# A change to a kernel

A Trainium2 kernel in raw Bass. Each change is traced through the code before it is run; then its result is given, and at the end why.

## The inputs

From the reference program:

~~~python
D_MODEL = 1024
BATCH = 1
SEQ = 1024
DEPTH = 1
DEC_BATCH = 8
DEC_SEQ = 1
PAST_LEN = 8192
PAGE_SIZE = 128
GDN_HEAD_DIM = 128
GDN_WIDTH = D_MODEL // 2
GDN_HEADS = GDN_WIDTH // GDN_HEAD_DIM
GDN_CHUNK = 64
CONV_WIDTH = 4
S5_CH_PER_GROUP = 16
S5_WIDTH = D_MODEL - GDN_WIDTH
S5_GROUPS = S5_WIDTH // S5_CH_PER_GROUP
S5_STATE = 64
MIX_WIDTH = GDN_WIDTH + S5_WIDTH
QKV_WIDTH = 3 * GDN_WIDTH
IN_COLS = QKV_WIDTH + GDN_WIDTH + 2 * GDN_HEADS + S5_WIDTH
N_EXPERTS = 16
N_EXPERT_GROUPS = 4
EXPERTS_PER_GROUP = N_EXPERTS // N_EXPERT_GROUPS
TOP_K = 2
D_EXPERT = 256
NORM_EPS = 1e-6
kernel_name = 'hymba_gdn_s5_grouped_moe_step'
~~~

The reference program's inputs, by name, type and shape:

~~~text
x_prompt: float32 [1, 1024, 1024]
x_sample: float32 [8, 1, 1024]
c_prompt: float32 [1, 1024]
c_sample: float32 [8, 1024]
state_conv: float32 [1, 8, 3, 1536]
state_gdn: float32 [1, 8, 4, 128, 128]
state_s5_re: float32 [1, 8, 32, 64]
state_s5_im: float32 [1, 8, 32, 64]
norm1_g: float32 [1, 1024]
norm2_g: float32 [1, 1024]
w_ada: float32 [1, 1024, 6144]
b_ada: float32 [1, 6144]
w_in: float32 [1, 1024, 2568]
conv_w: float32 [1, 4, 1536]
a_log: float32 [1, 4]
dt_bias: float32 [1, 4]
gdn_norm_g: float32 [1, 128]
s5_lambda_re: float32 [1, 32, 64]
s5_lambda_im: float32 [1, 32, 64]
s5_log_dt: float32 [1, 32]
s5_b_re: float32 [1, 32, 64, 16]
s5_b_im: float32 [1, 32, 64, 16]
s5_c_re: float32 [1, 32, 16, 64]
s5_c_im: float32 [1, 32, 16, 64]
s5_d: float32 [1, 512]
s5_glu_w: float32 [1, 512, 512]
s5_glu_b: float32 [1, 512]
s5_norm_g: float32 [1, 512]
w_out: float32 [1, 1024, 1024]
w_router: float32 [1024, 16]
b_router: float32 [16]
w_gate: float32 [1, 16, 1024, 256]
w_up: float32 [1, 16, 1024, 256]
w_down: float32 [1, 16, 256, 1024]
final_g: float32 [1024]
~~~

## The kernel

This version passes the check below. Parts that the changes do not touch are left out, as marked.

~~~python
from contextlib import ExitStack
import concourse.bass as bass
from concourse import mybir
ALU = mybir.AluOpType
ACT = mybir.ActivationFunctionType
AX = mybir.AxisListType
F32 = mybir.dt.float32
I32 = mybir.dt.int32
U32 = mybir.dt.uint32
P = 128
D = 1024
KD = D // P
SEQ = 1024
NT = SEQ // P
DEC = 8
T = SEQ + DEC
HEADS = 4
GW = 512
QKV = 3 * GW
MQ = QKV // P
CW = 4
GROUPS = 32
# ... lines 23 to 28 stand in the diff
EPS = 1e-6
SEG = T // 3
PI2 = 6.283185307179586
class Steps:
    def __init__(self, sem, at):
        self.sem, self.at, self.n = sem, at, 0
    def did(self, ins, name=None):
        ins.then_inc(self.sem, 1)
        self.n += 1
        if name is not None:
            self.at[name] = self.n
    def wait(self, eng, name):
        eng.wait_ge(self.sem, self.at.get(name, 1))
    def drain(self, eng):
        if self.n:
            eng.wait_ge(self.sem, self.n)
def emit(nc, A, O, marks):
    ctx = ExitStack()
    def sem(name):
        return ctx.enter_context(nc.semaphore(name))
    def steps(name):
        return Steps(sem(name), marks.setdefault(name, {}))
    def dram(name, shape, dt=F32):
        return nc.dram_tensor(name, shape, dt, kind="Internal").ap()
    with ctx:
        sb = lambda name, shape, dt=F32: ctx.enter_context(nc.sbuf_tensor(name, shape, dt))
        ps = [ctx.enter_context(nc.psum_tensor(f"bank{i}", [P, 512], F32)) for i in range(8)]
        ident = sb("ident", [P, P])
        vecT = sb("vecT", [P, 117])
        modT = sb("modT", [P, 48, 9])
        hw = sb("hw", [P, KD, T + D])
        hT, wr = hw[:, :, 0:T], hw[:, :, T:T + D]
        tail = sb("tail", [P, MQ, 3 + DEC])
# ... lines 62 to 64 left out
        def bc(ap, shape, axis=2):
            return ap.unsqueeze(axis).to_broadcast(shape)
# ... lines 67 to 86 left out
        NG = 8
# ... lines 88 to 98 left out
        ROUND = 12582912.0
        mid2 = ctx.enter_context(ExitStack())
        msb = lambda name, shape, dt=F32: mid2.enter_context(nc.sbuf_tensor(name, shape, dt))
        ZO = msb("ZO", [P, 18, GW])
        Z, Og = ZO[:, 0:9, :], ZO[:, 9:18, :]
        X = ZO[:, :, :].rearrange("p i n -> p (i n)").rearrange("p (i d) -> p i d", d=D)
# ... lines 105 to 174 left out
        zland = sem("zland")
        NE = NG * (NCH + 1)
        e_d, e_out = dram("e_d", (4, 2, P, NE)), [sem("e_out0"), sem("e_out1")]
# ... lines 178 to 180 left out
        def Es_(q, part):
            return Etab[q % 2][part]
# ... lines 183 to 188 stand in the diff
        with nc.Block() as block:
            @block.sync
            def _(sp):
                def load_ada(h):
                    for k in range(KD):
                        src = w_ada[:, k, 0:2 * D].rearrange("p (n h c) -> p h n c", n=2, h=2)[:, h]
                        sp.dma_start(ada_in(h, k), src).then_inc(ada_land[h][k // 2], 16)
                sp.dma_start(crow[0:1], A["c_prompt"].rearrange("b (h c) -> b h c", h=2)).then_inc(cland, 16)
                sp.dma_start(crow[1:9], A["c_sample"].rearrange("b (h c) -> b h c", h=2)).then_inc(cland, 16)
                for n, tiles in enumerate(XG):
                    for i in tiles:
                        if i < NT:
                            sp.dma_start(X[:, i, :], A["x_prompt"][0, i * P:(i + 1) * P, :]).then_inc(x_land[n], 16)
                        else:
                            sp.dma_start(X[0:DEC, NT, :], A["x_sample"].rearrange("b o d -> (b o) d")).then_inc(x_land[n], 16)
# ... lines 204 to 721 left out
                def tt(out, x, y, op, name=None, wait=True):
                    if wait:
                        dve.drain(v)
                    dve.did(v.tensor_tensor(out, x, y, op), name)
                def ts(out, x, c1, c2, op1, op2, name=None):
                    dve.drain(v)
                    dve.did(v.tensor_scalar(out, x, c1, c2, op1, op2) if c2 is not None else v.tensor_scalar(out, x, c1, None, op1), name)
# ... lines 729 to 908 left out
                    dve.did(v.tensor_tensor(Tx[:, i + 1:BL, 0:cols], Tx[:, i + 1:BL, 0:cols], part, ALU.subtract), "T")
# ... lines 910 to 921 left out
        REGION = -(-T // P)
        BLOCKS = EXPERTS * REGION + 4
        h2_d = dram("h2_d", (T, D))
        ids_d = dram("ids_d", (BLOCKS * P, 1), I32)
# ... lines 926 to 1374 left out
        t4 = lambda name, shape: s4.enter_context(nc.sbuf_tensor(name, shape, F32))
        yy = t4("yy", [P, 4 * T + 9 * GW])
        y1T = yy[:, 0:4 * T].rearrange("p (k n) -> p k n", k=4)
        Yt = yy[:, 4 * T:4 * T + 9 * GW].rearrange("p (i n) -> p i n", i=9)
        s4a = ctx.enter_context(ExitStack())
        t4 = lambda name, shape: s4a.enter_context(nc.sbuf_tensor(name, shape, F32))
# ... lines 1381 to 1414 left out
        with nc.Block() as block:
# ... lines 1416 to 1600 left out
            def _(v):
                def tt(out, x, y, op, name=None, wait=True):
                    if wait:
                        dve.drain(v)
                    dve.did(v.tensor_tensor(out, x, y, op), name)
# ... lines 1606 to 1634 left out
                for q in range(4):
# ... lines 1636 to 1649 left out
                    for bnk in range(2):
                        part = slice(4 * bnk, 4 * bnk + 4)
                        src, turned = (ps[x + bnk][:, :].rearrange("p (g n) -> p g n", g=4) for x in (0, 2))
# ... lines 1653 to 1668 left out
                    for n in ((), (0,), (1,), (2, 3))[q]:
                        pe.wait(v, f"adaT{n}")
                        m0 = 16 + 8 * n
                        dve.did(v.tensor_tensor(modT[:, m0:m0 + 8, :], ps[7][:, 256:328].rearrange("p (m n) -> p m n", m=8),
                                                bc(vecT[:, B_ADA + m0:B_ADA + m0 + 8], [P, 8, 9]), ALU.add), f"mod{n}")
        s4a.close()
# ... lines 1675 to 1682 stand in the diff
        s6 = ctx.enter_context(ExitStack())
        t6 = lambda name, shape, dt=F32: s6.enter_context(nc.sbuf_tensor(name, shape, dt))
        H2 = t6("H2", [P, 9, D])
# ... lines 1686 to 1689 left out
        g_land = sem("glu_land")
        gpe, gact, gdve = steps("s5_pe"), steps("s5_act"), steps("s5_dve")
        def glu_sync(sp):
            sp.dma_start(glu_w, A["s5_glu_w"][0].rearrange("(k p) n -> p k n", p=P)).then_inc(g_land, 16)
            sp.dma_start(glu_b, A["s5_glu_b"][0:1, :].to_broadcast([P, GW])).then_inc(g_land, 16)
            sp.dma_start(w_out[:, :, :], A["w_out"][0].rearrange("(k p) n -> p k n", p=P)).then_inc(land6, 16)
            sp.dma_start(X2[:, 0:NT, :], A["x_prompt"][0].rearrange("(i p) d -> p i d", p=P)).then_inc(land6, 16)
            sp.dma_start(X2[0:DEC, NT, :], A["x_sample"].rearrange("b o d -> (b o) d")).then_inc(land6, 16)
# ... lines 1698 to 1813 left out
        r6 = room(small_room[:, :])
# ... lines 1815 to 1818 left out
        shift_lg = r6(P, EXPERTS)
# ... lines 1820 to 1836 stand in the diff
        cnt, before = r6(*EE), r6(P, 10, EXPERTS)
        mk, tmp = r6(*EE), r6(*EE)
        ebase = r6(P, EXPERTS)
        pair = r6(P, 36, 3)
        pmax = r6(P, 36, 2)
# ... lines 1842 to 1851 stand in the diff
        ORDER = (0, 1, 2, NT, 3, 4, 5, 6, 7)
        ROUTED, PLACE = ((0, 1, 2), (NT,), (3, 4), (5, 6), (7,)), (0, 3, 4, 6, 8)
        BESIDE = {at: ORDER[at - 1 if at != 4 else 2] for at in range(1, 9) if at != 3}
        dec_part = H2[:, 7, :]
        scat = sem("scat")
# ... lines 1857 to 1859 left out
        xin = [moe_room(P, D) for p in range(2)]
        xT = [moe_room(P, KD, P) for p in range(2)]
        sg = [moe_room(P, FE) for p in range(2)]
        hh_ = [moe_room(P, FE) for p in range(2)]
        aT = [moe_room(P, 2, P) for p in range(2)]
        yo = [moe_room(P, D) for p in range(2)]
        who = [r6(P, 1).bitcast(I32) for p in range(2)]
        ids_f, who_f = r6(P, 1), r6(P, 1)
# ... lines 1868 to 1888 stand in the diff
        wide = hw[:, :, :].rearrange("p k t -> p (k t)")
        sq8 = wide[:, 0:2 * D].rearrange("p (b d) -> p b d", b=2)
        sqj = wide[:, 2 * D:3 * D]
        diag = wide[:, 3 * D:3 * D + 512].rearrange("p (b j n) -> p b j n", b=2, j=2)
        YA = 6
        ya = [wide[:, 2 * (n + 2) * D:2 * (n + 3) * D].rearrange("p (j d) -> p j d", j=2) for n in range(YA)]
        fland, ygot, y_fin = sem("fland"), [sem(f"ygot{n}") for n in range(YA)], [sem(f"y_fin{n}") for n in range(2)]
# ... lines 1896 to 2049 stand in the diff
                if i < NT:
                    sp.dma_start(O["y_p"][0, i * P:(i + 1) * P, :], yn[:, i % 2, :]).then_inc(y_fin[i % 2], 16)
# ... lines 2052 to 2055 left out
        def fin_gpsimd(g):
            dve.wait(g, "pos")
            g.wait_ge(y_done, 1)
            for i in range(9):
                n = P if i < NT else DEC
                if i >= YA:
                    fpe.wait(g, f"mix{i - YA}")
# ... lines 2063 to 2109 left out
        def fin_vector(v):
            fact.wait(v, "gt2")
            v.wait_ge(fland, 16)
            for i in range(11):
                if i < 9:
                    n = P if i < NT else DEC
                    gt = gt2P if i < NT else gt2D
                    mix = sq8[0:n, i % 2, :]
# ... lines 2118 to 2137 left out
        with nc.Block() as block:
            @block.sync
            def _(sp):
# ... lines 2141 to 2161 stand in the diff
                    pool.drain(g)
                    pool.did(g.tensor_tensor(pick16[:, :], pick16[:, :], ident[:, 32 * j:32 * j + EXPERTS], ALU.add))
# ... lines 2164 to 2168 left out
                pool.did(g.memset(before[:, 0, :], 0.0))
                pool.drain(g)
# ... lines 2171 to 2178 stand in the diff
                pool.drain(g)
                pool.did(g.affine_select(out=upx[:, :], in_=upx[:, :], compare_op=ALU.is_gt, fill=0.0, base=0,
                                         pattern=[[1, P]], channel_multiplier=-1), "consts")
# ... lines 2182 to 2185 left out
                for r, tiles in enumerate(ROUTED):
                    if r == 4:
                        g.wait_ge(scat, 16 * 16)
                        g.dma_start(who[0][:, :], ids_v[0]).then_inc(who_in[0], 16)
                        g.wait_ge(who_in[0], 16)
# ... lines 2191 to 2303 left out
            def _(a):
# ... lines 2305 to 2350 left out
                        scores(i)
                moe_scalar(a)
# ... lines 2353 to 2361 stand in the diff
                pool.wait(v, "consts")
                v.wait_ge(rland, 48)
# ... lines 2364 to 2366 left out
                def raw_logits(i):
                    pe.wait(v, f"lg{i}")
                    dve.did(v.scalar_tensor_tensor(out=lg[:, i, :], in0=ps[6][:, 256:256 + EXPERTS], scalar=small[:, 20 + i:21 + i], in1=shift_lg[:, :],
                                                   op0=ALU.mult, op1=ALU.add), f"lgr{i}")
                def choose(r):
                    lo, hi = ROUTED[r][0], ROUTED[r][-1] + 1
                    n, g = hi - lo, 4 * (hi - lo)
                    act.wait(v, f"lg{hi - 1}")
                    shape, one, two = [P, n, EXPERTS], oh1[:, lo:hi, :], oh2[:, lo:hi, :]
                    sl, m_ = sel[:, lo:hi, :], mk[:, lo:hi, :]
                    pr, pm = pair[:, 0:g, :], pmax[:, 0:g, :]
                    gs_, gt_ = gsum[:, 0:n, :], gtop[:, 0:n, :]
                    dve.did(v.tensor_tensor(sl, lg[:, lo:hi, :], bc(b_r[:, :], shape, 1), ALU.add))
                    x4 = sl.rearrange("p i (g a b) -> p (i g) a b", a=2, b=2)
# ... lines 2381 to 2418 stand in the diff
                    shape, m_, t_ = [P, n, EXPERTS], mk[:, lo:hi, :], tmp[:, lo:hi, :]
# ... lines 2420 to 2426 stand in the diff
                    dve.did(v.tensor_copy(spot[:, lo:hi, :], col[:, 5:7, lo:hi].rearrange("p n i -> p i n")), f"pos{r}")
                for at, i in enumerate(ORDER):
                    n = P if i < NT else DEC
                    row = rowsP if i < NT else rowsD
                    for half_ in range(2):
                        b, c0 = 2 * (at % 2) + half_, half_ * 512
# ... lines 2433 to 2442 left out
                        if (at, half_) == (8, 1):
# ... lines 2444 to 2450 stand in the diff
                    dve.did(v.tensor_scalar(small[0:n, 10 + i:11 + i], small[0:n, i:i + 1], 1.0 / D, EPS, ALU.mult, ALU.add), f"ms{i}")
# ... lines 2452 to 2459 left out
                    if at == 8:
                        place(4)
# ... lines 2462 to 2545 stand in the diff
        "norm1_g", "norm2_g", "w_ada", "b_ada", "w_in", "conv_w", "a_log", "dt_bias", "gdn_norm_g",
# ... lines 2547 to 2553 left out
    for _ in range(2):
# ... lines 2555 to 2568 left out
~~~

## The check

Each version is built for the chip and then run in the instruction-level simulator with its race detector on. The run must end, and the outputs must be finite and agree with the reference within bounds. A version can fail by a data race, a semaphore race, a deadlock, NaN or inf, wrong values, a read of memory that it has not written, or a refusal by the build. The simulator fills memory that was never written with NaN and refuses most reads of bytes that still belong to an earlier tile.

## Change 1, to the kernel above

~~~diff
--- before.py
+++ after.py
@@ -23,6 +23,8 @@
 CH = 16
 ST = 64
 LAGS = 8
+LANES = 2
+SLICE = P // LANES
 NCH = SEQ // LAGS
 EXPERTS = 16
 FE = 256
@@ -183,6 +185,8 @@
         def phase(q, part):
             return Etab[q % 2][part].rearrange("p (g n) -> p g n", g=NG)
         SLOTS = 2 * T // P + EXPERTS
+        LEAST = -(-(2 * T) // P)
+        MOST = -(-((2 * T + EXPERTS * (SLICE - 1)) // SLICE + LANES - 1) // LANES)
         ys_d = dram("ys_d", ((SLOTS + 4) * P, D))
         gate_land, conv_land, conv_out = sem("gate_land"), sem("conv_land"), sem("conv_out")
         pe, act, dve, pool = steps("s2_pe"), steps("s2_act"), steps("s2_dve"), steps("s2_pool")
@@ -1675,8 +1679,8 @@
         X2 = sb("X2", [P, 9, D])
         combine = sb("combine", [P, 9, 2])
         pos = sb("pos", [P, 9, 2], U32)
-        slot_t = sb("slot_t", [1, SLOTS + 2, 4], I32)
-        exp_t = sb("exp_t", [1, EXPERTS + 3], I32)
+        slot_t = sb("slot_t", [1, MOST + 1, 8], I32)
+        exp_t = sb("exp_t", [1, EXPERTS], I32)
         w_out = wr
         b_r = sb("b_r", [P, EXPERTS])
         land6, rland = sem("land6"), sem("rland")
@@ -1820,17 +1824,21 @@
         pick16, pick_dec = r6(P, EXPERTS), r6(P, DEC)
         h2T = V[:, :, :, :].rearrange("p g k c -> p (g k c)")[:, 3 * D:4 * D].rearrange("p (k n) -> p k n", k=KD)
         EE = [P, 9, EXPERTS]
-        wgu = hT[:, :, 0:SEQ].rearrange("p k (b n) -> p b k n", b=2)
-        wdn = y1T[:, :, :].rearrange("p k n -> p (k n)")[:, 0:4 * D].rearrange("p (b k n) -> p b k n", b=2, k=2)
+        BUFS = 3
+        wgu = hw[:, :, 0:(BUFS + 1) * 2 * FE].rearrange("p k (b n) -> p b k n", b=BUFS + 1)
+        wdn = yy[:, 0:(BUFS + 1) * 2 * D].rearrange("p (b k n) -> p b k n", b=BUFS + 1, k=2)
         wg_v = A["w_gate"][0].rearrange("e (k p) f -> e p k f", p=P)
         wu_v = A["w_up"][0].rearrange("e (k p) f -> e p k f", p=P)
         wd_v = A["w_down"][0].rearrange("e (k p) d -> e p k d", p=P)
-        gu_in, dn_in = ([sem(f"{n}_even"), sem(f"{n}_odd")] for n in ("gate_up_land", "down_land"))
-        def load_gate_up(sp, e, b):
+        gu_in, dn_in = ([sem(f"{n}_land{b}") for b in range(BUFS)] for n in ("gate_up", "down"))
+        gu_ready, dn_ready = sem("gu_ready"), sem("dn_ready")
+        gu_two, dn_two = ([sem(f"{n}_{e}") for e in ("act", "dve")] for n in ("gu_two", "dn_two"))
+        def load_gate_up(sp, e):
+            b = e % BUFS
             for dst, src in ((wgu[:, b, :, 0:FE], wg_v), (wgu[:, b, :, FE:2 * FE], wu_v)):
-                sp.dma_start(dst, src[bass.ds(e, 1)].rearrange("o p k f -> (o p) k f")).then_inc(gu_in[b], 16)
-        def load_down(sp, e, b):
-            sp.dma_start(wdn[:, b], wd_v[bass.ds(e, 1)].rearrange("o p k d -> (o p) k d")).then_inc(dn_in[b], 16)
+                sp.dma_start(dst, src[e]).then_inc(gu_in[b], 16)
+        def load_down(sp, e):
+            sp.dma_start(wdn[:, e % BUFS], wd_v[e]).then_inc(dn_in[e % BUFS], 16)
         ids, spot = r6(P, 9).bitcast(I32), r6(P, 9, 2).bitcast(U32)
         h2_out = sem("h2_out")
         lg, sel, oh1, oh2 = (r6(*EE) for _ in range(4))
@@ -1842,10 +1850,15 @@
         gsum, gtop = r6(P, 9, 4), r6(P, 9, 4)
         col = r6(P, 8, 9)
         rank_e = r6(P, 16)
-        S2_ = SLOTS + 2
+        S2_ = MOST + 1
         sidx = r6(P, S2_, EXPERTS)
         cmp_ = r6(P, S2_, EXPERTS)
         ex = r6(P, 5, EXPERTS)
+        el, blk = r6(P, S2_), r6(P, S2_)
+        listed_at = r6(P, S2_).bitcast(I32)
+        row_in = r6(P, 1)
+        e_row, q_row = r6(1, LANES, S2_), r6(1, LANES, S2_)
+        n_row, n_off = r6(1, BUFS, S2_), r6(1, BUFS)
         valid = r6(P, 1)
         upx = r6(P, P)
         ones_m = r6(P, P)
@@ -1868,21 +1881,21 @@
         hit = cmp_[:, :, :].rearrange("p s e -> p (s e)")[:, 0:2 * P].rearrange("p (j n) -> p j n", j=2)
         y_done = sem("y_done")
         who_in = [sem(f"who_in{p}") for p in range(2)]
-        listed = sem("listed")
         x_in, y_out = ([sem(f"{n}{p}") for p in range(2)] for n in ("x_in", "y_out"))
         y_half, xT_half = sem("y_half"), sem("xT_half")
         xT_ps, xT_sb, gu_ps, silu_sb, h_sb, aT_ps, aT_sb, dn_ps, y_sb = (sem(n) for n in (
             "xT_ps", "xT_sb", "gu_ps", "silu_sb", "h_sb", "aT_ps", "aT_sb", "dn_ps", "y_sb"))
         ids_v, ys_v = (x.rearrange("(s p) d -> s p d", p=P) for x in (ids_d, ys_d))
-        PAIRS = SLOTS // 2
-        def pairs(eng, body, tail=None):
-            body(0)
-            used = eng.value_load(exp_t[0:1, EXPERTS:EXPERTS + 1], min_val=EXPERTS // 2, max_val=PAIRS)
-            with eng.Fori(1, PAIRS) as it:
-                with eng.If(it < used):
-                    body(it)
-            if tail is not None:
-                tail(*(eng.value_load(exp_t[0:1, EXPERTS + n:EXPERTS + n + 1], min_val=n * EXPERTS // 2 - 1, max_val=n * PAIRS - 1) for n in (1, 2)))
+        def tiles(eng, body, tail):
+            for s in range(LEAST):
+                body(s)
+            used = eng.value_load(exp_t[0:1, EXPERTS - 1:EXPERTS], min_val=LEAST, max_val=MOST)
+            for s in range(LEAST, MOST + 1):
+                if s < MOST:
+                    with eng.If(used > s):
+                        body(s)
+                with eng.If(used == s):
+                    tail(s - 1)
         vrows = V[:, :, :, :].rearrange("p g k c -> p (g k c)")
         yn, gt2P, fg = vrows[:, 0:2 * D].rearrange("p (b d) -> p b d", b=2), vrows[:, 2 * D:3 * D], vrows[:, 3 * D:4 * D]
         gt2D = Yt[0:DEC, :, :].rearrange("p i n -> p (i n)")[:, 3 * D:4 * D]
@@ -1896,154 +1909,244 @@
         fpe, fact, fdve = steps("s8_pe"), steps("s8_act"), steps("s8_dve")
         def moe_sync(sp):
             dve.wait(sp, "slots")
-            with sp.Fori(1, EXPERTS // 2) as it:
-                for b in range(2):
-                    done = sp.value_load(exp_t[0:1, bass.ds(it * 2 + (b - 1), 1)], min_val=1, max_val=SLOTS)
-                    sp.wait_ge(gu_ps, done)
-                    load_gate_up(sp, it * 2 + b, b)
-                    sp.wait_ge(dn_ps, done)
-                    load_down(sp, it * 2 + b, b)
+            for e in range(BUFS, EXPERTS):
+                done = sp.value_load(exp_t[0:1, e - BUFS:e - BUFS + 1], min_val=1, max_val=MOST)
+                sp.wait_ge(gu_ps, done)
+                load_gate_up(sp, e)
+                sp.wait_ge(dn_ps, done)
+                load_down(sp, e)
         def moe_gpsimd(g):
-            def list_in(s, p):
-                at = g.value_load(slot_t[0:1, bass.ds(s, 1), 3], min_val=0, max_val=BLOCKS - 1)
-                g.dma_start(who[p][:, :], ids_v[bass.ds(at, 1)].rearrange("o p d -> p (o d)")).then_inc(who_in[p], 16)
-            def load(it, p):
-                g.wait_ge(who_in[p], it * 16 + 16)
-                g.sem_inc(listed, 1)
-                g.wait_ge(scat, 16 * 18)
-                g.indirect_dma_start(xin[p][:, :], None, h2_d, bass.IndirectOffsetOnAxis(ap=who[p][:, 0:1], axis=0)).then_inc(x_in[p], 16)
-            def body(it):
-                if isinstance(it, int):
-                    load(0, 1)
-                else:
-                    g.wait_ge(xT_ps, it * 2)
-                    load(it, 1)
-                g.wait_ge(xT_ps, it * 2 + 1)
-                list_in(it * 2 + 2, 0)
-                load(it + 1, 0)
-                g.wait_ge(x_in[1], it * 16 + 16)
-                list_in(it * 2 + 3, 1)
+            def list_in(s):
+                if s >= 2:
+                    g.wait_ge(x_in[s % 2], 16 * (s // 2))
+                g.indirect_dma_start(who[s % 2][:, :], None, ids_d, bass.IndirectOffsetOnAxis(ap=listed_at[:, s:s + 1], axis=0)).then_inc(who_in[s % 2], 16)
+            def rows_in(s):
+                g.wait_ge(who_in[s % 2], 16 * (s // 2 + 1))
+                if s >= 2:
+                    g.wait_ge(xT_ps, s - 1)
+                g.indirect_dma_start(xin[s % 2][:, :], None, h2_d, bass.IndirectOffsetOnAxis(ap=who[s % 2][:, 0:1], axis=0)).then_inc(x_in[s % 2], 16)
+            def weights(s, landed, first, unit, ready):
+                need = [g.value_load(slot_t[0:1, s, first + b:first + b + 1], min_val=1, max_val=unit * -(-EXPERTS // BUFS) + 1) for b in range(BUFS)]
+                for b in range(BUFS):
+                    g.wait_ge(landed[b], need[b])
+                g.sem_inc(ready, 1)
+            def body(s):
+                rows_in(s + 1)
+                if s + 2 <= MOST:
+                    list_in(s + 2)
+                weights(s + 1, gu_in, 2, 32, gu_ready)
+                if s > 0:
+                    weights(s, dn_in, 5, 16, dn_ready)
+            def tail(s):
+                weights(s, dn_in, 5, 16, dn_ready)
+                g.wait_ge(x_in[(s + 1) % 2], 16 * ((s + 1) // 2 + 1))
             g.wait_ge(h2_out, 16 * 9)
             dve.wait(g, "who")
             g.indirect_dma_start(xin[0][:, :], None, h2_d, bass.IndirectOffsetOnAxis(ap=who[0][:, 0:1], axis=0)).then_inc(x_in[0], 16)
             g.wait_ge(scat, 16 * 18)
-            dve.wait(g, "blocks")
-            list_in(1, 1)
+            dve.wait(g, "listed")
+            list_in(1)
             dve.wait(g, "slots")
-            pairs(g, body)
+            tiles(g, body, tail)
+        def second(eng, s):
+            return 0 if s == 0 else eng.value_load(slot_t[0:1, s, 1:2], min_val=0, max_val=BUFS - 1)
+        def gate_up_copy(eng, copy, n, s):
+            b = second(eng, s)
+            if s == 0:
+                eng.wait_ge(gu_in[0], 33)
+            else:
+                eng.wait_ge(gu_ready, s)
+                eng.wait_ge(gu_ps, s)
+            copy(wgu[:, BUFS, 4 * n:4 * n + 4, :], wgu[:, bass.ds(b, 1), 4 * n:4 * n + 4, :].rearrange("p o k n -> p (o k) n")).then_inc(gu_two[n], 1)
+        def down_copy(eng, copy, n, s):
+            b = second(eng, s)
+            if s == 0:
+                eng.wait_ge(dn_in[0], 17)
+            else:
+                eng.wait_ge(dn_ready, s)
+                eng.wait_ge(dn_ps, s)
+            copy(wdn[:, BUFS, n, :], wdn[:, bass.ds(b, 1), n, :].rearrange("p o n -> p (o n)")).then_inc(dn_two[n], 1)
         def moe_tensor(t):
-            def buffer(s):
-                if isinstance(s, int) and s == 0:
-                    return 0, 16, 16
-                return (t.value_load(slot_t[0:1, bass.ds(s, 1), 0], min_val=0, max_val=1),
-                        *(t.value_load(slot_t[0:1, bass.ds(s, 1), n], min_val=0, max_val=16 * EXPERTS // 2) for n in (1, 2)))
-            def transposes(it, p, s):
-                t.wait_ge(x_in[p], (it + 1) * 16)
-                if not (isinstance(s, int) and s == 0):
+            def buffers(s):
+                first = 0 if s == 0 else t.value_load(slot_t[0:1, s, 0:1], min_val=0, max_val=BUFS - 1)
+                return first, BUFS
+            def transposes(s):
+                p = s % 2
+                t.wait_ge(x_in[p], 16 * (s // 2 + 1))
+                if s > 0:
                     t.wait_ge(xT_sb, s)
                 for k in range(KD):
                     mm = t.transpose(ps[k // 4][:, (k % 4) * P:(k % 4 + 1) * P], xin[p][:, k * P:(k + 1) * P], ident[:, :])
                 mm.then_inc(xT_ps, 1)
-            def act_transposes(p, s):
+            def act_transposes(s):
                 t.wait_ge(h_sb, s + 1)
                 for k in range(2):
-                    mm = t.transpose(ps[4][:, k * P:(k + 1) * P], hh_[p][:, k * P:(k + 1) * P], ident[:, :])
+                    mm = t.transpose(ps[4][:, k * P:(k + 1) * P], hh_[s % 2][:, k * P:(k + 1) * P], ident[:, :])
                 mm.then_inc(aT_ps, 1)
-            def down(p, s):
-                buf, even, odd = buffer(s)
+            def gate_up(s, bufs):
+                p = s % 2
+                t.wait_ge(xT_sb, s + 1)
+                if s == 0:
+                    t.wait_ge(gu_in[0], 33)
+                else:
+                    t.wait_ge(gu_ready, s)
+                if s >= 2:
+                    t.wait_ge(h_sb, s - 1)
+                for k in range(KD):
+                    if k % 4 == 0:
+                        t.wait_ge(gu_two[k // 4], s + 1)
+                    for j in range(LANES):
+                        lane = slice(j * SLICE, (j + 1) * SLICE)
+                        mm = t.matmul(ps[2 + p][lane, :], xT[p][:, k, lane], wgu[:, bass.ds(bufs[j], 1), k, :].rearrange("p o n -> p (o n)"),
+                                      start=(k == 0), stop=(k == KD - 1))
+                mm.then_inc(gu_ps, 1)
+            def down(s, bufs):
                 t.wait_ge(aT_sb, s + 1)
-                t.wait_ge(dn_in[0], even)
-                t.wait_ge(dn_in[1], odd)
-                if not (isinstance(s, int) and s == 0):
+                if s > 0:
                     t.wait_ge(y_sb, s)
+                if s == 0:
+                    t.wait_ge(dn_in[0], 17)
+                else:
+                    t.wait_ge(dn_ready, s)
+                t.wait_ge(dn_two[0], s + 1)
+                t.wait_ge(dn_two[1], s + 1)
                 for half_ in range(2):
                     for k in range(2):
-                        mm = t.matmul(ps[5 + half_][:, :], aT[p][:, k, :],
-                                      wdn[:, bass.ds(buf, 1), k, half_ * 512:(half_ + 1) * 512].rearrange("p o n -> p (o n)"),
-                                      start=(k == 0), stop=(k == 1))
+                        for j in range(LANES):
+                            lane = slice(j * SLICE, (j + 1) * SLICE)
+                            mm = t.matmul(ps[5 + half_][lane, :], aT[s % 2][:, k, lane],
+                                          wdn[:, bass.ds(bufs[j], 1), k, half_ * 512:(half_ + 1) * 512].rearrange("p o n -> p (o n)"),
+                                          start=(k == 0), stop=(k == 1))
                 mm.then_inc(dn_ps, 1)
-            def body(it):
-                for p in range(2):
-                    s = it * 2 + p
-                    static = isinstance(it, int)
-                    if static and s == 1:
-                        dve.wait(t, "slots")
-                    buf, even, odd = buffer(s)
-                    t.wait_ge(xT_sb, s + 1)
-                    t.wait_ge(gu_in[0], even * 2)
-                    t.wait_ge(gu_in[1], odd * 2)
-                    if not (static and s < 2):
-                        t.wait_ge(h_sb, s - 1)
-                    for k in range(KD):
-                        mm = t.matmul(ps[2 + p][:, :], xT[p][:, k, :], wgu[:, bass.ds(buf, 1), k, :].rearrange("p o n -> p (o n)"),
-                                      start=(k == 0), stop=(k == KD - 1))
-                    mm.then_inc(gu_ps, 1)
-                    if not (static and s == 0):
-                        act_transposes(1 - p, s - 1)
-                    transposes(it + p, 1 - p, s + 1)
-                    if not (static and s == 0):
-                        down(1 - p, s - 1)
-            def tail(it, s):
-                act_transposes(1, s)
-                down(1, s)
-            transposes(0, 0, 0)
-            pairs(t, body, tail)
+            def body(s):
+                gate_up(s, buffers(s))
+                if s > 0:
+                    act_transposes(s - 1)
+                transposes(s + 1)
+                if s > 0:
+                    down(s - 1, buffers(s - 1))
+                elif s == 0:
+                    dve.wait(t, "slots")
+            def tail(s):
+                act_transposes(s)
+                down(s, buffers(s))
+            for j in range(LANES):
+                if j == 0:
+                    dve.wait(t, "el")
+                mm = t.matmul(ps[5][0:1, P + j * S2_:P + (j + 1) * S2_], ident[:, j * SLICE:j * SLICE + 1], el[:, :], start=True, stop=True)
+            pe.did(mm, "e_rows")
+            transposes(0)
+            tiles(t, body, tail)
         def moe_scalar(a):
-            def out(it, p, s):
+            def out(s):
+                p = s % 2
                 a.wait_ge(dn_ps, s + 1)
-                if not (isinstance(it, int) and it == 0):
-                    a.wait_ge(y_out[p], it * 16)
+                if s >= 2:
+                    a.wait_ge(y_out[p], 16 * (s // 2))
                 a.activation(yo[p][:, 0:512], ps[5][:, :], ACT.Copy).then_inc(y_half, 1)
                 a.activation(yo[p][:, 512:D], ps[6][:, :], ACT.Copy).then_inc(y_sb, 1)
                 a.wait_ge(y_half, s + 1)
                 a.wait_ge(y_sb, s + 1)
-                a.dma_start(ys_v[bass.ds(s, 1)].rearrange("o p d -> (o p) d"), yo[p][:, :]).then_inc(y_out[p], 16)
-            def body(it):
+                a.dma_start(ys_v[s], yo[p][:, :]).then_inc(y_out[p], 16)
+            def body(s):
+                p = s % 2
+                a.wait_ge(gu_ps, s + 1)
+                if s >= 2:
+                    a.wait_ge(h_sb, s - 1)
+                a.activation(sg[p][:, :], ps[2 + p][:, 0:FE], ACT.Silu).then_inc(silu_sb, 1)
+                gate_up_copy(a, copy, 0, s + 1)
+                if s > 0:
+                    out(s - 1)
+                down_copy(a, copy, 0, s)
+            def tail(s):
+                out(s)
                 for p in range(2):
-                    s = it * 2 + p
-                    static = isinstance(it, int)
-                    if static and s == 1:
-                        dve.wait(a, "slots")
-                    a.wait_ge(gu_ps, s + 1)
-                    if not (static and s < 2):
-                        a.wait_ge(h_sb, s - 1)
-                    a.activation(sg[p][:, :], ps[2 + p][:, 0:FE], ACT.Silu).then_inc(silu_sb, 1)
-                    if not (static and s == 0):
-                        out(it - 1 + p, 1 - p, s - 1)
-            def tail(it, s):
-                out(it, 1, s)
-                for p in range(2):
-                    a.wait_ge(y_out[p], it * 16 + 16)
-                    a.activation(sg[p][:, 0:1], sg[p][:, 0:1], ACT.Copy).then_inc(silu_sb if p == 0 else y_done, 1)
-            pairs(a, body, tail)
-        def x_copier(v):
-            def x_copy(p, s):
+                    a.wait_ge(y_out[p], 16 * ((s + 2 - p) // 2))
+                a.activation(sg[0][:, 0:1], sg[0][:, 0:1], ACT.Copy).then_inc(y_done, 1)
+            copy = lambda out, in_: a.activation(out, in_, ACT.Copy)
+            dve.wait(a, "el")
+            gate_up_copy(a, copy, 0, 0)
+            dve.wait(a, "slots")
+            tiles(a, body, tail)
+        def moe_vector(v, positions):
+            def x_copy(s):
+                p = s % 2
                 v.wait_ge(xT_ps, s + 1)
-                if not (isinstance(s, int) and s < 2):
+                if s >= 2:
                     v.wait_ge(gu_ps, s - 1)
                 v.tensor_copy(xT[p][:, 0:4, :].rearrange("p k n -> p (k n)"), ps[0][:, :]).then_inc(xT_half, 1)
                 v.wait_ge(xT_half, s + 1)
                 v.tensor_copy(xT[p][:, 4:8, :].rearrange("p k n -> p (k n)"), ps[1][:, :]).then_inc(xT_sb, 1)
-            return x_copy
-        def moe_vector(v, positions, x_copy):
-            def body(it):
-                for p in range(2):
-                    s = it * 2 + p
-                    static = isinstance(it, int)
-                    v.wait_ge(silu_sb, s + 1)
-                    if not (static and s < 2):
-                        v.wait_ge(aT_ps, s - 1)
-                    v.tensor_tensor(hh_[p][:, :], sg[p][:, :], ps[2 + p][:, FE:2 * FE], ALU.mult).then_inc(h_sb, 1)
-                    if not (static and s == 0):
-                        a_copy(1 - p, s - 1, None if static and s < 3 else s - 2)
-                    x_copy(1 - p, s + 1)
-            def a_copy(p, s, down_done):
+            def a_copy(s):
                 v.wait_ge(aT_ps, s + 1)
-                if down_done is not None:
-                    v.wait_ge(dn_ps, down_done)
-                v.tensor_copy(aT[p][:, :, :].rearrange("p k n -> p (k n)"), ps[4][:, 0:FE]).then_inc(aT_sb, 1)
-            positions()
-            pairs(v, body, lambda it, s: a_copy(1, s, it * 2))
+                if s >= 2:
+                    v.wait_ge(dn_ps, s - 1)
+                v.tensor_copy(aT[s % 2][:, :, :].rearrange("p k n -> p (k n)"), ps[4][:, 0:FE]).then_inc(aT_sb, 1)
+            def body(s):
+                p = s % 2
+                if s == 0:
+                    gate_up_copy(v, v.tensor_copy, 1, 0)
+                    x_copy(0)
+                    expert_rows(v)
+                    positions()
+                    dve.wait(v, "slots")
+                else:
+                    a_copy(s - 1)
+                gate_up_copy(v, v.tensor_copy, 1, s + 1)
+                x_copy(s + 1)
+                v.wait_ge(silu_sb, s + 1)
+                if s >= 2:
+                    v.wait_ge(aT_ps, s - 1)
+                v.tensor_tensor(hh_[p][:, :], sg[p][:, :], ps[2 + p][:, FE:2 * FE], ALU.mult).then_inc(h_sb, 1)
+                down_copy(v, v.tensor_copy, 1, s)
+            tiles(v, body, a_copy)
+        def tt(v, out, x, y, op, name=None):
+            dve.drain(v)
+            dve.did(v.tensor_tensor(out, x, y, op), name)
+        def ts(v, out, x, c1, c2, op1, op2, name=None):
+            dve.drain(v)
+            dve.did(v.tensor_scalar(out, x, c1, c2, op1, op2) if op2 else v.tensor_scalar(out, x, c1, c2, op1), name)
+        def slices(v):
+            n_, upto, left = ex[:, 0, :], ex[:, 1, :], ex[:, 4, :]
+            SS = [P, S2_, EXPERTS]
+            dve.did(v.tensor_scalar(n_, ps[5][:, 0:EXPERTS], 1.0 / SLICE, 0.5 - 0.5 / SLICE, ALU.mult, ALU.add))
+            ts(v, n_, n_, ROUND, -ROUND, ALU.add, ALU.add)
+            ts(v, n_, n_, 1.0, None, ALU.max, None)
+            ts(v, n_[:, 0:1], n_[:, 0:1], float(LANES), None, ALU.max, None)
+            dve.drain(v)
+            dve.did(v.tensor_tensor_scan(upto, ex[:, 3, :], n_, 0.0, ALU.mult, ALU.add))
+            dve.did(v.tensor_scalar(left, n_, -1.0, float(REGION * LANES), ALU.mult, ALU.add))
+            tt(v, cmp_[:, :, :], bc(upto, SS, 1), sidx[:, :, :], ALU.is_le)
+            dve.drain(v)
+            dve.did(v.tensor_reduce(el[:, :], cmp_[:, :, :], AX.X, ALU.add), "el")
+            tt(v, cmp_[:, :, :], cmp_[:, :, :], bc(left, SS, 1), ALU.mult)
+            dve.drain(v)
+            dve.did(v.tensor_reduce(blk[:, :], cmp_[:, :, :], AX.X, ALU.add))
+            tt(v, blk[:, :], blk[:, :], sidx[:, :, 0], ALU.add)
+            ts(v, blk[:, :], blk[:, :], float(BLOCKS * LANES - 1), float(SLICE), ALU.min, ALU.mult)
+            ts(v, blk[:, :], blk[:, :], row_in[:, 0:1], None, ALU.add, None)
+            dve.drain(v)
+            dve.did(v.tensor_copy(listed_at[:, :], blk[:, :]), "listed")
+        def expert_rows(v):
+            pe.wait(v, "e_rows")
+            dve.did(v.tensor_scalar(e_row[:, :, :].rearrange("p j s -> p (j s)"), ps[5][0:1, P:P + LANES * S2_], float(EXPERTS - 1), None, ALU.min))
+            ts(v, q_row, e_row, 1.0 / BUFS, 0.5 / BUFS - 0.5, ALU.mult, ALU.add)
+            ts(v, q_row, q_row, ROUND, -ROUND, ALU.add, ALU.add)
+            dve.drain(v)
+            dve.did(v.scalar_tensor_tensor(out=q_row, in0=q_row, scalar=-float(BUFS), in1=e_row, op0=ALU.mult, op1=ALU.add))
+            dve.drain(v)
+            dve.did(v.tensor_copy(slot_t[:, :, 0:LANES].rearrange("p s j -> p j s"), q_row))
+            last_e = e_row[:, LANES - 1, :]
+            ts(v, q_row[:, 0, :], last_e, 1.0 / BUFS, None, ALU.mult, None)
+            tt(v, n_row, bc(q_row[:, 0, :], [1, BUFS, S2_], 1), bc(n_off, [1, BUFS, S2_]), ALU.add)
+            ts(v, n_row, n_row, ROUND, -ROUND, ALU.add, ALU.add)
+            dve.drain(v)
+            dve.did(v.tensor_scalar(slot_t[:, :, 2:2 + BUFS].rearrange("p s b -> p b s"), n_row, 32.0, 1.0, ALU.mult, ALU.add))
+            dve.did(v.tensor_scalar(slot_t[:, :, 5:5 + BUFS].rearrange("p s b -> p b s"), n_row, 16.0, 1.0, ALU.mult, ALU.add))
+            ts(v, ex[0:1, 3, :], ex[0:1, 1, :], 1.0 / LANES, 0.5 - 0.5 / LANES, ALU.mult, ALU.add)
+            ts(v, ex[0:1, 3, :], ex[0:1, 3, :], ROUND, -ROUND, ALU.add, ALU.add)
+            dve.drain(v)
+            dve.did(v.tensor_copy(exp_t[:, :], ex[0:1, 3, :]), "slots")
         def fin_sync(sp):
             for i in range(9):
                 fdve.wait(sp, f"yn{i}")
@@ -2141,21 +2244,29 @@
                 glu_sync(sp)
                 gpe.wait(sp, "glu8")
                 for e in range(2):
-                    load_down(sp, e, e)
+                    load_down(sp, e)
                 for i in ORDER:
                     n = P if i < NT else DEC
-                    if i in (ORDER[5], ORDER[8]):
-                        e = (ORDER[5], ORDER[8]).index(i)
-                        pe.wait(sp, f"mix{ORDER[4] if e == 0 else i}_1")
-                        load_gate_up(sp, e, e)
+                    if i == ORDER[5]:
+                        pe.wait(sp, f"mix{ORDER[4]}_1")
+                        load_gate_up(sp, 0)
+                    elif i == ORDER[8]:
+                        pe.wait(sp, f"mix{i}_1")
+                        load_gate_up(sp, 1)
+                        load_gate_up(sp, 2)
                     dve.wait(sp, f"H2_{i}")
                     sp.dma_start(h2_d[i * P:i * P + n, :], H2[0:n, i, :]).then_inc(h2_out, 16)
+                    if i == NT:
+                        load_down(sp, 2)
                 pe.wait(sp, f"lg{ORDER[8]}")
                 sp.dma_start(fg, A["final_g"].unsqueeze(0).to_broadcast([P, D])).then_inc(fland, 16)
                 moe_sync(sp)
                 fin_sync(sp)
             @block.gpsimd
             def _(g):
+                for b in range(BUFS):
+                    g.sem_inc(gu_in[b], 1)
+                    g.sem_inc(dn_in[b], 1)
                 pool.did(g.tensor_copy(pick16[:, :], ident[:, 0:EXPERTS]))
                 pool.did(g.tensor_copy(pick_dec[:, :], ident[:, 32 - DEC:32]))
                 for j in range(1, 4):
@@ -2171,8 +2282,15 @@
                 pool.did(g.memset(valid[0:DEC, :], 1.0))
                 for e in range(16):
                     pool.did(g.memset(rank_e[:, e:e + 1], float(16 - e)))
-                pool.did(g.iota(sidx[:, :, :], pattern=[[1, S2_], [0, EXPERTS]], base=0, channel_multiplier=0,
-                                allow_small_or_imprecise_dtypes=True))
+                for j in range(LANES):
+                    lane = slice(j * SLICE, (j + 1) * SLICE)
+                    pool.drain(g)
+                    pool.did(g.iota(sidx[lane, :, :], pattern=[[LANES, S2_], [0, EXPERTS]], base=j, channel_multiplier=0,
+                                    allow_small_or_imprecise_dtypes=True))
+                    pool.did(g.iota(row_in[lane, :], pattern=[[0, 1]], base=0, channel_multiplier=1, allow_small_or_imprecise_dtypes=True))
+                pool.drain(g)
+                for b in range(BUFS):
+                    pool.did(g.memset(n_off[:, b:b + 1], (BUFS - b + 0.5) / BUFS - 0.5))
                 pool.did(g.iota(ids, pattern=[[P, 9]], base=0, channel_multiplier=1))
                 pool.did(g.iota(ebase[:, :], pattern=[[REGION * P, EXPERTS]], base=0, channel_multiplier=0,
                                 allow_small_or_imprecise_dtypes=True))
@@ -2353,9 +2471,6 @@
                 fin_scalar(a)
             @block.vector
             def _(v):
-                def tt(out, x, y, op, name=None):
-                    dve.drain(v)
-                    dve.did(v.tensor_tensor(out, x, y, op), name)
                 glu_vector(v)
                 act.wait(v, "rowP5")
                 v.wait_ge(land6, 48)
@@ -2381,38 +2496,38 @@
                     dve.drain(v)
                     dve.did(v.tensor_tensor(pm, x4[:, :, :, 0], x4[:, :, :, 1], ALU.max))
                     dve.did(v.tensor_tensor(pr[:, :, 0:2], x4[:, :, :, 0], x4[:, :, :, 1], ALU.add))
-                    tt(pr[:, :, 2], pm[:, :, 0], pm[:, :, 1], ALU.add)
+                    tt(v, pr[:, :, 2], pm[:, :, 0], pm[:, :, 1], ALU.add)
                     dve.drain(v)
                     dve.did(v.tensor_reduce(gs_.rearrange("p i g -> p (i g)"), pr, AX.X, ALU.max))
                     dve.drain(v)
                     c0, c1 = col[:, 0, 0:n], col[:, 1, 0:n]
                     dve.did(v.tensor_reduce(c0, gs_, AX.X, ALU.max))
-                    tt(gt_, gs_, bc(c0, [P, n, 4]), ALU.is_equal)
-                    tt(gt_, gt_, bc(rank_e[:, 12:16], [P, n, 4], 1), ALU.mult)
+                    tt(v, gt_, gs_, bc(c0, [P, n, 4]), ALU.is_equal)
+                    tt(v, gt_, gt_, bc(rank_e[:, 12:16], [P, n, 4], 1), ALU.mult)
                     dve.drain(v)
                     dve.did(v.tensor_reduce(c0, gt_, AX.X, ALU.max))
-                    tt(gt_, gt_, bc(c0, [P, n, 4]), ALU.is_equal)
+                    tt(v, gt_, gt_, bc(c0, [P, n, 4]), ALU.is_equal)
                     dve.drain(v)
                     dve.did(v.tensor_scalar(gt_, gt_, 1e30, -1e30, ALU.mult, ALU.add))
-                    tt(sl.rearrange("p i (g r) -> p (i g) r", r=4), sl.rearrange("p i (g r) -> p (i g) r", r=4),
+                    tt(v, sl.rearrange("p i (g r) -> p (i g) r", r=4), sl.rearrange("p i (g r) -> p (i g) r", r=4),
                        gt_.rearrange("p i g -> p (i g)").unsqueeze(2).to_broadcast([P, g, 4]), ALU.add)
                     for oh in (one, two):
                         dve.drain(v)
                         dve.did(v.tensor_reduce(c1, sl, AX.X, ALU.max))
-                        tt(m_, sl, bc(c1, shape), ALU.is_equal)
-                        tt(m_, m_, bc(rank_e[:, :], shape, 1), ALU.mult)
+                        tt(v, m_, sl, bc(c1, shape), ALU.is_equal)
+                        tt(v, m_, m_, bc(rank_e[:, :], shape, 1), ALU.mult)
                         dve.drain(v)
                         dve.did(v.tensor_reduce(c1, m_, AX.X, ALU.max))
-                        tt(oh, m_, bc(c1, shape), ALU.is_equal)
+                        tt(v, oh, m_, bc(c1, shape), ALU.is_equal)
                         if oh is one:
                             dve.drain(v)
                             dve.did(v.scalar_tensor_tensor(out=sl, in0=oh, scalar=-2e30, in1=sl, op0=ALU.mult, op1=ALU.add))
-                    tt(cnt[:, lo:hi, :], one, two, ALU.add)
+                    tt(v, cnt[:, lo:hi, :], one, two, ALU.add)
                     if hi == 9:
                         dve.drain(v)
                         dve.did(v.tensor_scalar(cnt[:, NT, :], cnt[:, NT, :], valid[:, :], None, ALU.mult))
                     for x in range(n):
-                        tt(before[:, PLACE[r] + x + 1, :], before[:, PLACE[r] + x, :], cnt[:, lo + x, :], ALU.add, f"cnt{r}")
+                        tt(v, before[:, PLACE[r] + x + 1, :], before[:, PLACE[r] + x, :], cnt[:, lo + x, :], ALU.add, f"cnt{r}")
                 def place(r):
                     lo, hi = ROUTED[r][0], ROUTED[r][-1] + 1
                     n = hi - lo
@@ -2420,7 +2535,7 @@
                     pe.wait(v, f"ranks{r}")
                     dve.did(v.tensor_tensor(t_, ps[7][:, 0:n * EXPERTS].rearrange("p (i e) -> p i e", e=EXPERTS), bc(ebase[:, :], shape, 1), ALU.add))
                     for j, oh in enumerate((oh1, oh2)):
-                        tt(m_, oh[:, lo:hi, :], t_, ALU.mult)
+                        tt(v, m_, oh[:, lo:hi, :], t_, ALU.mult)
                         dve.drain(v)
                         dve.did(v.tensor_reduce(col[:, 5 + j, lo:hi], m_, AX.X, ALU.add))
                     dve.drain(v)
@@ -2444,7 +2559,7 @@
                             choose(3)
                         pe.wait(v, f"mix{i}_{half_}")
                         dve.did(v.tensor_tensor(H2[0:n, i, c0:c0 + 512], ps[b][0:n, :], row[0:n, 0, c0:c0 + 512], ALU.mult), f"mix{i}_{half_}")
-                    tt(X2[0:n, i, :], X2[0:n, i, :], H2[0:n, i, :], ALU.add, f"x1_{i}")
+                    tt(v, X2[0:n, i, :], X2[0:n, i, :], H2[0:n, i, :], ALU.add, f"x1_{i}")
                     if at == 8:
                         place(3)
                     act.wait(v, f"ss{i}")
@@ -2462,84 +2577,36 @@
                         pool.wait(v, "numbers")
                         for j in range(2):
                             dve.did(v.tensor_scalar(hit[:, j, :], pos_n[:, :], col[:, 5 + j, i:i + 1], None, ALU.is_equal), "hit")
-                    tt(H2[0:n, i, :], H2[0:n, i, :], row[0:n, 2, :], ALU.add, f"H2_{i}")
-                b4 = lambda c: c.unsqueeze(2).to_broadcast(EE)
+                    tt(v, H2[0:n, i, :], H2[0:n, i, :], row[0:n, 2, :], ALU.add, f"H2_{i}")
                 v.wait_ge(who_in[0], 16)
                 dve.did(v.tensor_copy(who_f[:, :], who[0][:, :]))
                 pe.wait(v, "who")
-                tt(who_f[:, :], who_f[:, :], ps[4][:, 0:1], ALU.add)
+                tt(v, who_f[:, :], who_f[:, :], ps[4][:, 0:1], ALU.add)
                 dve.drain(v)
                 dve.did(v.tensor_copy(who[0][:, :], who_f[:, :]), "who")
-                dve.did(v.tensor_scalar(ex[:, 0, :], ps[5][:, 0:EXPERTS], 1.0 / P, 127.0 / P - 127.0 / 256, ALU.mult, ALU.add))
-                dve.drain(v)
-                dve.did(v.tensor_scalar(ex[:, 0, :], ex[:, 0, :], ROUND, -ROUND, ALU.add, ALU.add))
-                dve.drain(v)
-                dve.did(v.tensor_scalar(ex[:, 0, :], ex[:, 0, :], 1.0, None, ALU.max))
-                dve.drain(v)
-                dve.did(v.tensor_tensor_scan(ex[:, 1, :], ex[:, 3, :], ex[:, 0, :], 0.0, ALU.mult, ALU.add))
-                dve.did(v.tensor_scalar(ex[:, 4, :], ex[:, 0, :], -1.0, float(REGION), ALU.mult, ALU.add))
-                tt(cmp_[:, :, :], bc(ex[:, 1, :], [P, S2_, EXPERTS], 1), sidx[:, :, :], ALU.is_le)
-                dve.drain(v)
-                dve.did(v.tensor_reduce(sidx[:, :, 2], cmp_[:, :, :], AX.X, ALU.add))
-                tt(cmp_[:, :, :], cmp_[:, :, :], bc(ex[:, 4, :], [P, S2_, EXPERTS], 1), ALU.mult)
-                dve.drain(v)
-                dve.did(v.tensor_reduce(sidx[:, :, 1], cmp_[:, :, :], AX.X, ALU.add))
-                tt(sidx[0:1, :, 1:2], sidx[0:1, :, 1:2], sidx[0:1, :, 0:1], ALU.add)
-                dve.drain(v)
-                dve.did(v.tensor_scalar(slot_t[:, :, 3:4], sidx[0:1, :, 1:2], float(BLOCKS - 1), None, ALU.min), "blocks")
-                x_copy = x_copier(v)
-                x_copy(0, 0)
-                dve.did(v.tensor_copy(sidx[:, :, 0], sidx[:, :, 2]))
-                dve.drain(v)
-                dve.did(v.tensor_scalar(sidx[:, :, 0], sidx[:, :, 0], float(EXPERTS - 1), None, ALU.min))
-                dve.drain(v)
-                e_, half_e, par = (x[0:1, :, 0:1] for x in (sidx, cmp_, sidx[:, :, 1:2]))
-                def ts(out, x, c1, c2):
-                    dve.drain(v)
-                    dve.did(v.tensor_scalar(out, x, c1, c2, ALU.mult, ALU.add))
-                ts(half_e, e_, 0.5, -0.25)
-                dve.drain(v)
-                dve.did(v.tensor_scalar(half_e, half_e, ROUND, -ROUND, ALU.add, ALU.add))
-                dve.drain(v)
-                dve.did(v.scalar_tensor_tensor(out=par, in0=half_e, scalar=-2.0, in1=e_, op0=ALU.mult, op1=ALU.add))
-                tt(e_, half_e, par, ALU.add)
-                dve.drain(v)
-                dve.did(v.tensor_copy(slot_t[:, :, 0:1], par))
-                ts(slot_t[:, :, 1:2], half_e, 16.0, 16.0)
-                dve.drain(v)
-                dve.did(v.tensor_scalar(e_, e_, 1.0, 16.0, ALU.max, ALU.mult))
-                dve.drain(v)
-                dve.did(v.tensor_copy(slot_t[:, :, 2:3], e_))
-                dve.did(v.tensor_tensor(ex[:, 2, :], ex[:, 1, :], ex[:, 0, :], ALU.subtract))
-                ts(ex[0:1, 3, 0:1], ex[0:1, 1, EXPERTS - 1:EXPERTS], 0.5, 0.25)
-                dve.did(v.tensor_copy(exp_t[:, 0:EXPERTS], ex[0:1, 2, :]))
-                dve.drain(v)
-                dve.did(v.tensor_scalar(ex[0:1, 3, 0:1], ex[0:1, 3, 0:1], ROUND, -ROUND, ALU.add, ALU.add))
-                dve.drain(v)
-                dve.did(v.tensor_copy(exp_t[:, EXPERTS:EXPERTS + 1], ex[0:1, 3, 0:1]))
-                ts(exp_t[:, EXPERTS + 1:EXPERTS + 2], ex[0:1, 3, 0:1], 1.0, -1.0)
-                ts(exp_t[:, EXPERTS + 2:EXPERTS + 3], ex[0:1, 3, 0:1], 2.0, -1.0)
-                dve.at["slots"] = dve.n
+                slices(v)
                 def positions():
                     dve.drain(v)
-                    dve.did(v.scalar_tensor_tensor(out=ex[:, 2, :], in0=ex[:, 2, :], scalar=float(P), in1=ebase[:, :], op0=ALU.mult, op1=ALU.subtract))
-                    tt(sel[:, :, :], tmp[:, :, :], bc(ex[:, 2, :], EE, 1), ALU.add)
+                    dve.did(v.tensor_tensor(ex[:, 2, :], ex[:, 1, :], ex[:, 0, :], ALU.subtract))
+                    dve.drain(v)
+                    dve.did(v.scalar_tensor_tensor(out=ex[:, 2, :], in0=ex[:, 2, :], scalar=float(SLICE), in1=ebase[:, :], op0=ALU.mult, op1=ALU.subtract))
+                    tt(v, sel[:, :, :], tmp[:, :, :], bc(ex[:, 2, :], EE, 1), ALU.add)
                     for n, oh in enumerate((oh1, oh2)):
-                        tt(mk[:, :, :], oh[:, :, :], sel[:, :, :], ALU.mult)
+                        tt(v, mk[:, :, :], oh[:, :, :], sel[:, :, :], ALU.mult)
                         dve.drain(v)
                         dve.did(v.tensor_reduce(col[:, 5 + n, :], mk[:, :, :], AX.X, ALU.add))
                     dve.drain(v)
                     dve.did(v.tensor_copy(pos[:, :, :], col[:, 5:7, :].rearrange("p n i -> p i n")), "pos")
                     for n, oh in enumerate((oh1, oh2)):
-                        tt(tmp[:, :, :], oh[:, :, :], lg[:, :, :], ALU.mult)
+                        tt(v, tmp[:, :, :], oh[:, :, :], lg[:, :, :], ALU.mult)
                         dve.drain(v)
                         dve.did(v.tensor_reduce(col[:, 2 + n, :], tmp[:, :, :], AX.X, ALU.add))
-                    tt(col[:, 4, :], col[:, 2, :], col[:, 3, :], ALU.add)
+                    tt(v, col[:, 4, :], col[:, 2, :], col[:, 3, :], ALU.add)
                     dve.drain(v)
                     dve.did(v.reciprocal(col[:, 4, :], col[:, 4, :]))
                     for n in range(2):
-                        tt(combine[:, :, n], col[:, 2 + n, :], col[:, 4, :], ALU.mult, "combine")
-                moe_vector(v, positions, x_copy)
+                        tt(v, combine[:, :, n], col[:, 2 + n, :], col[:, 4, :], ALU.mult, "combine")
+                moe_vector(v, positions)
                 fin_vector(v)
         s6.close()
 _INS = ["x_prompt", "x_sample", "c_prompt", "c_sample", "state_conv", "state_gdn", "state_s5_re", "state_s5_im",
~~~

### Trace

1. Hunks in order.
 - Constants: `LANES = 2`, `SLICE = 64`, `LEAST`, `MOST`.
 - `slot_t` becomes [1, MOST+1, 8] and `exp_t` [1, 16].
 - `wgu` now takes columns 0:2048 of `hw` and `wdn` takes 0:8192 of `yy`. Each has three load buffers plus a fourth filled by copies. New semaphores are `gu_ready`, `dn_ready`, `gu_two`, `dn_two`.
 - `S2_` = MOST+1, with small `r6` tables.
 - `tiles` replaces `pairs`.
 - The MoE bodies on all five queues are rewritten: `ps[2]`, `ps[3]`, `ps[5]`, `ps[6]` are written in two 64-partition lanes, and `ps[5]` row 0 carries `e_rows`.
 - Sync prologue loads three experts. GpSimd adds 1 to each landing semaphore and builds `sidx` per lane.
 - `tt` gets `v` as an argument. The slot arithmetic moves into `slices` and `expert_rows`.

2. Bounds. T = 1032. LEAST = ceil(2064/128) = 17. For MOST, (2064 + 16*63)//64 = 48, and ceil(49/2) = 25. Empty experts cost 64 instead of 63, still floor 48, and expert 0's minimum of two slices adds at most 1: 49 slices, 25 tiles. The fewest slices are 33, so 17 tiles. `min_val` and `max_val` hold. `ys_d` has 36 blocks, enough.

3. Rounding. Count 64: 1 + 0.492 rounds to 1. Count 65: 1.508 rounds to 2. Buffer index: round((e-1)/3) gives 0,0,0,1, so e-3q is e%3. The need count for e=0 has arguments 1, 1/3+1/6-1/2 = 0 and -1/3 for b = 0,1,2: needs 33,1,1. At e=15: 6,5,5, so at most 193. `exp_t` is upto/2 + 0.25 rounded, a ceiling. All are right.

4. List rows. `blk` = 18e + (slice - upto[e-1]), times 64, plus `row_in`, which matches 9-block expert regions. For the tiles past the end that are listed (at most two) el = 16, giving 288 plus a few, below the clamp of 295. The fill of `ids_d` is in left-out lines. Output row (upto-n)*64 + rank is tile g//2, lane g%2, in agreement with `positions`.

5. PSUM. Do the lanes clear each other with `start=(k == 0)`? The Trainium skill's PSUM page gives the cleared zone as the bank times the 32-partition quadrants written. Lanes 0:64 and 64:128 share none. The `e_rows` matmuls both start in quadrant 0 of `ps[5]`, but only bits are cleared and nothing accumulates. PE waits for "el", whose count covers the DVE read of the expert counts. `down(0)` on that bank follows `dve.wait(t, "slots")`, after DVE has read the rows. This closes.

6. Prologue overlaps. `wgu[2]` covers columns 1024:1536 and `wgu[3]` 1536:2048, both partly in `wr` = `w_out`. `load_gate_up(sp, 2)` follows `pe.wait(sp, f"mix{i}_1")` at the last tile, the last `w_out` matmul. The copy into `wgu[3]` follows "el" on scalar and program order after the counts on vector. `wdn[2]` is 4096:6144, over `Yt`; its load follows `H2_8`. `wdn[3]` is 6144:8192, and `gt2D` lies at 7200:8224 on eight partitions. Its writer is left out; the printed wait is `fact.wait(v, "gt2")` in the final phase.

7. Deadlock. If tile s needs last expert e+1, its load waits for done(e-2). Experts e-1 and e-2 own at least one slice each, so upto(e-2) <= 2s-1 and done <= s. The preceding `load_down(e)` needs done(e-3) <= s-1. GpSimd in `body(s)` issues `rows_in(s + 1)` before waiting for gate weights of s+1, and these need at most `dn_ps` = s. PE reaches `down(s-1)` with `dn_two` = s from the previous bodies, `dn_ready` = s-1 from the previous GpSimd body, and `a_copy(s - 1)` first in vector's body. First trips: `body(0)` uses static buffer 0, and PE waits "slots" before `buffers(1)`. Last: used-1 waits for all sixteen loads, and done(12) <= used-1. No cycle.

8. Semaphore counts. `gu_in[0]` needs 33 = 1 + 16 + 16, so all increments are required. Expert 3 loads only after `gu_ps` passes expert 0's tiles. A need of 1 is met by GpSimd's own earlier increment. The queue page advises a DMA semaphore at 0 at first use and multiples of 16. Here the offset of 1 is added into every need, so no partial transfer meets a wait.

9. Copies in steady state. `copy(wgu[:, BUFS, ...])` for tile s waits `gu_ps` >= s, so the previous readers are finished. PE waits `gu_two[k // 4]` >= s+1 before reading. `down` waits both `dn_two`. This closes for every tile that runs.

10. Last trip, used = 17. Scalar `body(16)` issues `gate_up_copy(a, copy, 0, s + 1)` for tile 17, and vector issues its half. Both write `wgu` buffer 3. `gate_up(17)` never runs; PE goes to `tail(16)`, so nobody waits `gu_two` >= 18. What covers these two writes? `y_done` comes from `a.activation(sg[0]...)`, preceded by waits on `y_out` only. Vector's later `aT_sb` and `h_sb` come from other instructions, with no wait on `gu_two[1]` between.

11. Who touches those bytes next? `fin_gpsimd` waits `dve.wait(g, "pos")` and `g.wait_ge(y_done, 1)`, then the `ya` buffers are filled. `ya` is `wide[4096:16384]`. Buffer 3 at k is 2056k+1536 to 2056k+2048. For k=2 that is 5648:6160, in `ya[0]`; for k=4 it is 9760:10272, in `ya[2]`. The scalar half (k 2, 3) and vector half (k 4 to 7) both overlap. "pos" was reached in vector's `body(0)`, long before. So the write to be covered and the next writer share no waited semaphore.

12. Does later completion on the same engine cover them? The Trainium skill's pages call the ACT and DVE queues strict FIFO and attach completion to the instruction's own semaphore, but the DVE page warns that same-engine order without a wait does not make a dependent read safe. In these places the kernel itself does not rely on it: `v.wait_ge(xT_half, s + 1)` stands between two independent copies so that `xT_sb` covers both, and scalar waits both `y_half` and `y_sb`. Under that accounting, the copies for tile `used` race with the final gathers. In time they finish long before, so values would be unharmed. The exact line of the gather is left out, so its printed waits are the evidence.

13. Small space: `sidx` and `cmp_` shrink by 256 floats and new tables add 264, a net 8. The capacity of `small_room` is not printed.

14. Weighing. Arithmetic, lanes, weights and progress close. The one open place is the speculative `gate_up_copy` of the tile after the last, unordered by any waited semaphore with the reuse of `hw` as `ya`. If later same-engine completion is accepted as order, the version passes. The forecast is a data race, with moderate confidence.

Verdict before the run: it fails with a data race (chance of passing: 47 in 100).

### Result

The version passed the check. It also gave the right result on a Trainium2 chip.

## Why change 1 passed

A near version was refused by the build:

~~~text
AssertionError: ran out of SBUF while allocating tensor H2 (dt.float32[128, 9, 1024]); need 36864B, have 36832B (base=192512, top=229344)
  line 2632, in kernel: nc = program(lambda: bacc.Bacc("TRN2", target_bir_lowering=False, num_devices=1),
  line 2625, in program: emit(nc, A, O, marks)
  line 1689, in emit: H2 = t6("H2", [P, 9, D])
  line 1688, in <lambda>: t6 = lambda name, shape, dt=F32: s6.enter_context(nc.sbuf_tensor(name, shape, dt))
~~~

From that version to this one:

~~~diff
--- before.py
+++ after.py
@@ -1680,5 +1680,5 @@
         combine = sb("combine", [P, 9, 2])
         pos = sb("pos", [P, 9, 2], U32)
-        slot_t = sb("slot_t", [1, MOST + 1, 12], I32)
+        slot_t = sb("slot_t", [1, MOST + 1, 8], I32)
         exp_t = sb("exp_t", [1, EXPERTS], I32)
         w_out = wr
@@ -1935,9 +1935,9 @@
                 if s + 2 <= MOST:
                     list_in(s + 2)
-                weights(s + 1, gu_in, 4, 32, gu_ready)
+                weights(s + 1, gu_in, 2, 32, gu_ready)
                 if s > 0:
-                    weights(s, dn_in, 8, 16, dn_ready)
+                    weights(s, dn_in, 5, 16, dn_ready)
             def tail(s):
-                weights(s, dn_in, 8, 16, dn_ready)
+                weights(s, dn_in, 5, 16, dn_ready)
                 g.wait_ge(x_in[(s + 1) % 2], 16 * ((s + 1) // 2 + 1))
             g.wait_ge(h2_out, 16 * 9)
@@ -2142,6 +2142,6 @@
             ts(v, n_row, n_row, ROUND, -ROUND, ALU.add, ALU.add)
             dve.drain(v)
-            dve.did(v.tensor_scalar(slot_t[:, :, 4:4 + BUFS].rearrange("p s b -> p b s"), n_row, 32.0, 1.0, ALU.mult, ALU.add))
-            dve.did(v.tensor_scalar(slot_t[:, :, 8:8 + BUFS].rearrange("p s b -> p b s"), n_row, 16.0, 1.0, ALU.mult, ALU.add))
+            dve.did(v.tensor_scalar(slot_t[:, :, 2:2 + BUFS].rearrange("p s b -> p b s"), n_row, 32.0, 1.0, ALU.mult, ALU.add))
+            dve.did(v.tensor_scalar(slot_t[:, :, 5:5 + BUFS].rearrange("p s b -> p b s"), n_row, 16.0, 1.0, ALU.mult, ALU.add))
             ts(v, ex[0:1, 3, :], ex[0:1, 1, :], 1.0 / LANES, 0.5 - 0.5 / LANES, ALU.mult, ALU.add)
             ts(v, ex[0:1, 3, :], ex[0:1, 3, :], ROUND, -ROUND, ALU.add, ALU.add)
~~~

The rule comes from the message: `H2` needs 36864 B per partition at the point where it is allocated. [128, 9, 1024] float32 is 9·1024·4 = 36864 B. The near version had 36832 B left, 32 B short.

The differing allocation is `slot_t`. MOST is 25, so [1, 26, 12] I32 takes 26·12·4 = 1248 B, and `slot_t = sb("slot_t", [1, MOST + 1, 8], I32)` takes 832 B. That frees 416 B and leaves 37248 B, 384 B more than `H2` needs. A one-partition tile still costs its bytes on every partition.

The narrow table also has to stay consistent. The writers fill `0:LANES`, `2:2 + BUFS` and `5:5 + BUFS`, which is 0:2, 2:5 and 5:8, all eight columns without overlap. The readers `weights(s + 1, gu_in, 2, 32, gu_ready)` and `weights(s, dn_in, 5, 16, dn_ready)` use the same starts.

The last speculative copies into `wgu` buffer 3 are ordered with the `ya` gathers if completion on an engine follows its queue. Vector's copy precedes `a_copy`, which raises `aT_sb`, then `dn_ps`, then scalar's `out` and `y_done`. Scalar's copy precedes the `y_done` instruction on its own strict-FIFO queue. The race detector raised nothing, and the chip's result was right.

The trace in hindsight. The forecast was wrong. Steps 10, 11 and 12 failed. Step 10 says `y_done` is preceded by waits on `y_out` only, but scalar's `tail` first runs `out(s)`, which waits `dn_ps`, `y_half` and `y_sb`. Step 11 says the writes "share no waited semaphore" with the gathers, but the printed chain `aT_sb`, `dn_ps`, `y_done` leads from an instruction behind vector's copy to `g.wait_ge(y_done, 1)`. Step 12 set aside in-order completion by citing the Vector page's warning. That warning concerns a dependent read on the same engine with no wait, which is another case. The Trainium skill calls both queues strict FIFO.

Step 13 counted only the `r6` tables (its net of 8 floats is right) and never visited `slot_t`. That tile grew from 34·4·4 = 544 B to 832 B, while `exp_t` shrank from 76 B to 64 B. The total margin cannot be formed from the printed code.

Step 3 gives wrong arguments for e=0. `n_off` is (3 - b + 0.5)/3 - 0.5, which is about 0.667, 0.333 and 0. These round to 1, 0, 0, so the needs 33, 1, 1 stand. In step 11 the k=2 and k=4 pieces also straddle into `ya[1]` and `ya[3]`, and the k=1 piece, 3592:4104, reaches eight columns into `ya[0]`, which the step left out.

Step 6 says that both `wgu[2]` and `wgu[3]` lie partly in `wr`. `wr` is columns 1032:2056, so `wgu[3]`, at 1536:2048, lies wholly in it. Step 7 names the wrong experts for its bound: `upto(e-2) <= 2s-1` follows from the slices of experts e-1 and e, not e-1 and e-2. The bound itself stands, since every expert owns at least one slice.

To carry over. When a copy runs one tile ahead and its last result is unused, follow the later instructions on the same engine to the semaphore that the next writer of those bytes waits on before calling it a race. When a one-partition table is widened near a full SBUF, count its bytes as charged on every partition.
